# A change to a kernel

A Trainium2 kernel in Tile for eight cores. Each change is traced through the code before it is run; then its result is given, and at the end why.

## The inputs

From the reference program:

~~~python
D_MODEL = 1024
BATCH = 1
SEQ = 2048
DEPTH = 1
GRID_W = 64
CTX_LEN = 256
HEAD_DIM = 64
ATTN_WIDTH = D_MODEL // 2
N_Q_HEADS = ATTN_WIDTH // HEAD_DIM
N_KV_HEADS = N_Q_HEADS // 4
Q_PER_KV = N_Q_HEADS // N_KV_HEADS
KV_WIDTH = N_KV_HEADS * HEAD_DIM
WINDOW = 128
BLOCK = 128
ROPE_BASE = 10000.0
RWKV_WIDTH = D_MODEL // 2
RWKV_HEAD_DIM = 64
RWKV_HEADS = RWKV_WIDTH // RWKV_HEAD_DIM
DECAY_LORA = 32
ICLR_LORA = 32
GATE_LORA = 96
RWKV_IN_WIDTH = 3 * RWKV_WIDTH + DECAY_LORA + ICLR_LORA + GATE_LORA
SHORT_CONV = 3
N_BRANCHES = 2
IN_WIDTH = ATTN_WIDTH + 2 * KV_WIDTH + RWKV_IN_WIDTH + N_BRANCHES * D_MODEL
D_FF = 4 * D_MODEL
N_MOD = 6
NORM_EPS = 1e-6
LNX_EPS = 1e-5 * RWKV_HEAD_DIM
IN_SPLITS = [ATTN_WIDTH, ATTN_WIDTH + KV_WIDTH, ATTN_WIDTH + 2 * KV_WIDTH,
             ATTN_WIDTH + 2 * KV_WIDTH + RWKV_IN_WIDTH]
kernel_name = "hybrid_gqa_rwkv7_dit_block"
_drawn_inputs = setup_float32
def setup_float32(seed: int = 0) -> dict:
    key = jax.random.key(0)
    ks = iter(jax.random.split(key, 32))
    def nrm(shape, s):
        return jax.random.normal(next(ks), shape, jnp.float32) * s
    D = D_MODEL
    L = DEPTH
    conv_base = jnp.asarray([0.25, 1.0, 0.25], jnp.float32)[None, :, None]
    return {
        "x": nrm((BATCH, SEQ, D), 1.0),
        "c": nrm((BATCH, D), 1.0),
        "ctx": nrm((BATCH, CTX_LEN, D), 1.0),
        "c_ctx": nrm((D,), 1.0),
        "w_ada": nrm((L, D, N_MOD * D), 0.5 * D ** -0.5),
        "b_ada": nrm((L, N_MOD * D), 0.02),
        "norm1_g": 1.0 + nrm((L, D), 0.05),
        "w_in": nrm((L, D, IN_WIDTH), D ** -0.5),
        "sink": nrm((L, N_Q_HEADS), 0.5),
        "conv_w": conv_base + nrm((L, SHORT_CONV, RWKV_IN_WIDTH), 0.05),
        "decay_w0": nrm((L, 2, RWKV_WIDTH), 0.5),
        "decay_w2": nrm((L, 2, DECAY_LORA, RWKV_WIDTH), DECAY_LORA ** -0.5),
        "iclr_a0": nrm((L, 2, RWKV_WIDTH), 0.5),
        "iclr_a2": nrm((L, 2, ICLR_LORA, RWKV_WIDTH), ICLR_LORA ** -0.5),
        "gate_g2": nrm((L, GATE_LORA, RWKV_WIDTH), GATE_LORA ** -0.5),
        "k_k": 1.0 + nrm((L, RWKV_WIDTH), 0.1),
        "k_a": 1.0 + nrm((L, RWKV_WIDTH), 0.1),
        "r_k": nrm((L, RWKV_HEADS, RWKV_HEAD_DIM), 0.1),
        "lnx_w": 1.0 + nrm((L, RWKV_WIDTH), 0.05),
        "lnx_b": nrm((L, RWKV_WIDTH), 0.02),
        "w_branch_attn": nrm((L, ATTN_WIDTH, D), ATTN_WIDTH ** -0.5),
        "w_branch_rwkv": nrm((L, RWKV_WIDTH, D), RWKV_WIDTH ** -0.5),
        "w_out": nrm((L, D, D), D ** -0.5),
        "norm2_g": 1.0 + nrm((L, D), 0.05),
        "w_mlp_up": nrm((L, D, D_FF), D ** -0.5),
        "w_mlp_down": nrm((L, D_FF, D), D_FF ** -0.5),
        "norm_f_g": 1.0 + nrm((D,), 0.05),
    }
def setup_float32(seed=0):
    import zlib
    import numpy as np
    out = dict(_drawn_inputs(seed))
    spreads = {}
    factors = {'ctx': 5.159,
     'norm1_g': 3.713,
     'sink': 8.0,
     'decay_w0': 3.491,
     'decay_w2': 3.727,
     'k_k': 200.0,
     'k_a': 3.036,
     'lnx_w': 64.0,
     'lnx_b': 200.0,
     'norm2_g': 8.0}
    for name, (base, spread) in spreads.items():
        noise = np.random.default_rng([zlib.crc32(name.encode()), seed]).standard_normal(out[name].shape)
        drawn = base * np.exp(spread * noise) if base else spread * noise
        out[name] = jnp.asarray(drawn.astype(out[name].dtype))
    for name, factor in factors.items():
        out[name] = (out[name] * factor).astype(out[name].dtype)
    return out
def setup_inputs():
    return {k: jnp.asarray(v).astype(jnp.bfloat16) for k, v in setup_float32(0).items()}
~~~

## The kernel

This version passes the check below. Parts that the changes do not touch are left out, as marked.

~~~python
import numpy as np
import concourse.bass as bass
from concourse import mybir
from concourse.kernels.custom_comms.mesh import tile_mesh_allgather_device, tile_mesh_alltoall_device
F32 = mybir.dt.float32
BF = mybir.dt.bfloat16
ALU = mybir.AluOpType
AF = mybir.ActivationFunctionType
AXX = mybir.AxisListType.X
PSUM = bass.MemoryType.PSUM
GRP = [list(range(8))]
ALL8 = ("core_a", "core_b", "hbm")
C0 = 19.4
DEC = float(np.exp(-0.5) / 2)
NEG = -30000.0
STAG = 3
def input_shard_spec():
    return {
        "x": (None, ALL8, None),
        "ctx": (None, ALL8, None),
        "decay_w0": (None, None, ALL8),
        "decay_w2": (None, None, None, ALL8),
# ... lines 23 to 30 left out
def _bf16(a):
    import ml_dtypes
    return np.ascontiguousarray(np.asarray(a, np.float32).astype(ml_dtypes.bfloat16))
def _consts():
    i = np.arange(128)
    ident = np.eye(128, dtype=np.float32)
    J, I = i[:, None], i[None, :]
# ... lines 38 to 40 left out
    m1 = np.concatenate([mf, mr], 0)
# ... lines 42 to 76 left out
def _nbytes(shape, dt):
    n = 4 if dt == F32 else 2
    for s in shape[1:]:
        n *= s
    return n
def kernel(tc, ins, outs):
    nc = tc.nc
    out = outs[0]
    TS, TT, STT = nc.vector.tensor_scalar, nc.vector.tensor_tensor, nc.vector.scalar_tensor_tensor
    PTT, PTS = nc.gpsimd.tensor_tensor, nc.gpsimd.tensor_scalar
    MM, TR = nc.tensor.matmul, nc.tensor.transpose
    ACT = nc.scalar.activation
    ld = nc.sync.dma_start
    g = nc.gpsimd.dma_start
    VC = nc.vector.tensor_copy
    def AC(out, in_):
        nc.scalar.copy(out=out, in_=in_)
# ... lines 94 to 98 left out
    P = tc.alloc_tile_pool(name="persist", bufs=1)
    A = tc.alloc_tile_pool(name="arena", bufs=1)
    def pt(shape, dt, name):
        return P.tile(shape, dt, name=name)
    hs = [slice(0, 64), slice(64, 128)]
    class Reg:
        def __init__(self, start_kb):
            self.o = int(start_kb * 1024)
        def __call__(self, shape, dt, name, bufs=1):
            n = (_nbytes(shape, dt) + 31) // 32 * 32
            o = self.o
            self.o += n * bufs
            def make():
                return A.tile(shape, dt, name=name, tag=name, bufs=bufs, offset=o)
            return make
    def one(reg, shape, dt, name):
        return reg(shape, dt, name)()
# ... lines 116 to 120 left out
    PR = one(rX, [32, 128], BF, "PR")
# ... lines 122 to 128 left out
    xnTB = one(rH, [128, 8, 128], BF, "xnTB")
    halo = one(rH, [128, 8, 256], BF, "halo")
    mallA = one(rH, [2, 8, 2, 128], BF, "mallA")
    rZ = Reg(160)
    wada = one(rZ, [128, 8, 6, 128], BF, "wada")
    rZ.o += 8192
    mrow = one(rZ, [2, 6, 128], BF, "mrow")
# ... lines 136 to 139 left out
    K = pt([128, cpacked.shape[1]], BF, "K")
    ko = [0]
    def kc(n):
        ko[0] += n
        return K[:, ko[0] - n : ko[0]]
# ... lines 145 to 148 left out
    PN = one(rX, [8, 128], BF, "PN")
    nc.vector.memset(PR[:], 0.0)
    ld(out=xt[:, 0], in_=xv[0])
    ld(out=xc[:], in_=ins["ctx"][0])
    ld(out=xt[:, 1], in_=xv[1])
# ... lines 154 to 157 left out
    la(out=PN[:], in_=ins["norm1_g"][0].rearrange("(k p) -> k p", p=128))
    pid = nc.partition_id()
    wa = ins["w_ada"][0].rearrange("(p k) (j c) -> p k j c", k=8, j=6)
    for j in (0, 1):
        ld(out=wada[:, :, j], in_=wa[:, :, j, bass.ds(pid * 128, 128)])
    bview = ins["b_ada"][:].rearrange("o (j c) -> o j c", j=6)
    ld(out=bada[:], in_=bview[:, :, bass.ds(pid * 128, 128)])
    w_in = ins["w_in"][0].rearrange("(k p) n -> p k n", p=128)
    for j, o in enumerate((768, 768 + 512, 768 + 1024)):
        ld(out=wown[:, :, j * 64 : j * 64 + 64], in_=w_in[:, :, bass.ds(pid * 64 + o, 64)])
    nc.gpsimd.tensor_copy(out=wown[0:1, 0, 192:193], in_=xt[0:1, 1, 0:1])
    ld(out=wown[:, :, 192:256], in_=w_in[:, :, 2304:2368])
    nc.gpsimd.tensor_copy(out=PR[0:32, 0:128], in_=xt[0:32, 1, 0:128])
    ld(out=PR[0:1, :], in_=ins["decay_w0"][:].rearrange("o d c -> o (d c)"))
    ld(out=PR[1:2, :], in_=ins["iclr_a0"][:].rearrange("o d c -> o (d c)"))
    cw = ins["conv_w"][0]
    ld(out=PR[5:8, 0:64], in_=cw[:, bass.ds(pid * 64, 64)])
    ld(out=PR[5:8, 64:128], in_=cw[:, bass.ds(pid * 64 + 512, 64)])
    ld(out=PR[8:11, 0:64], in_=cw[:, bass.ds(pid * 64 + 1024, 64)])
    ld(out=PR[8:11, 64:128], in_=cw[:, 1536:1600])
    ld(out=PR[2:3, 0:64], in_=ins["k_k"][:, :])
    ld(out=PR[3:4, 0:64], in_=ins["k_a"][:, :])
    ld(out=PR[4:5, 0:64], in_=ins["r_k"][0])
    ld(out=PR[11:14, 0:96], in_=cw[:, 1600:1696])
    ld(out=PR[24:32, :], in_=ins["norm2_g"][0].rearrange("(k p) -> k p", p=128))
    zW = pt([128, 128], BF, "zW")
    aW = pt([128, 128], BF, "aW")
    nc.gpsimd.memset(zW[:], 0.0)
    nc.gpsimd.memset(aW[:], 0.0)
    for d in range(2):
        ld(out=zW[64:96, d * 64 : d * 64 + 64], in_=ins["decay_w2"][0, d])
        ld(out=aW[96:128, d * 64 : d * 64 + 64], in_=ins["iclr_a2"][0, d])
    ss = pt([128, 4], F32, "ss")
    nc.vector.memset(ss[:], 1.0)
    mhalf = pt([128, 4], F32, "mhalf")
    nc.gpsimd.memset(mhalf[:], -0.5)
    ones2 = pt([1, 2], BF, "ones2")
    nc.vector.memset(ones2[:], 1.0)
    rmask = pt([128, 512], F32, "rmask")
    nc.gpsimd.memset(rmask[:], 1.0)
    nc.gpsimd.memset(rmask[:].rearrange("p (t c) -> p t c", c=64)[:, :, 0:1], 0.0)
    rstd = pt([128, 4], F32, "rstd")
    ACT(out=ss[0:1, 3:4], in_=ss[0:1, 3:4], func=AF.Tanh)
    dcol = pt([128, 12], F32, "dcol")
    nc.gpsimd.memset(dcol[0:64, 6:7], C0)
    nc.gpsimd.memset(dcol[64:128, 6:7], -C0)
    nc.gpsimd.memset(dcol[0:64, 7:8], -C0)
    nc.gpsimd.memset(dcol[64:128, 7:8], C0)
    rkc = pt([128, 2], BF, "rkc")
    nc.gpsimd.memset(rkc[:, 1:2], 0.5)
    PS0 = tc.alloc_tile_pool(name="ps0", bufs=2, space=PSUM)
    STT(out=junk[:, 0], in0=xt[:, 0], scalar=1.0, in1=xt[:, 0], op0=ALU.mult, op1=ALU.mult, accum_out=ss[:, 0:1])
    ACT(out=junk[0:32, 1], in_=xc[:], func=AF.Square, accum_out=ss[0:32, 2:3])
    ACT(out=junk[:, 1], in_=xt[:, 1], func=AF.Square, accum_out=ss[:, 1:2])
    for a, b in ((0, 1), (2, 3), (1, 2)):
        PTS(out=rstd[:, a:b], in0=ss[:, a:b], scalar1=1.0 / 1024, scalar2=1e-6, op0=ALU.mult, op1=ALU.add)
        PTT(out=rstd[:, a:b], in0=rstd[:, a:b], in1=mhalf[:, a:b], op=ALU.pow)
    TS(out=xn[:, 0], in0=xt[:, 0], scalar1=rstd[:, 0:1], scalar2=None, op0=ALU.mult)
    TS(out=xcn[:], in0=xc[:], scalar1=rstd[0:32, 2:3], scalar2=None, op0=ALU.mult)
    def sendA(kt):
        pst = PS0.tile([128, 4, 160], BF, name="pstA", tag="pst")
# ... lines 219 to 224 left out
        if kt == 0:
            VC(out=xnTA[:, kt : kt + 4], in_=pst[:])
        else:
            nc.scalar.copy(out=xnTA[0:1, kt, 0:1], in_=mrow[0:1, 0, 0:1])
            AC(xnTA[:, kt : kt + 4], pst[:])
        tile_mesh_allgather_device(tc, hallA[kt // 4][:], xnTA[:, kt : kt + 4], "R p k n -> S p R k n", replica_groups=GRP, stream=f"h{kt // 4}")
    sendA(0)
    cbf = cb[:].rearrange("p j k -> p (j k)")
    ACT(out=th0[:], in_=cbf, func=AF.Tanh, scale=0.5)
    TS(out=th0[:], in0=th0[:], scalar1=0.5, scalar2=0.5, op0=ALU.mult, op1=ALU.add)
    TT(out=sc[:].rearrange("p j k -> p (j k)"), in0=th0[:], in1=cbf, op=ALU.mult)
    def modrows(pm, j0, j1):
        n = (j1 - j0) * 128
        MM(pm, lhsT=ones2[:], rhs=bada[:, j0:j1, :].rearrange("p j c -> p (j c)"), start=True, stop=False)
        for kt in range(8):
            MM(pm, lhsT=sc[:, :, kt], rhs=wada[:, kt, j0:j1, :], start=False, stop=kt == 7)
        AC(mrow[:, j0:j1, :].rearrange("p j c -> p (j c)"), pm)
    pm0 = PS0.tile([2, 512], F32, name="pm", tag="pm", bufs=1)
# ... lines 243 to 246 left out
    for kt in range(0, 8, 4):
        pst = PS0.tile([128, 4, 128], BF, name="pstB", tag="pst")
# ... lines 249 to 253 left out
    tile_mesh_allgather_device(tc, hallB[:], xnTB[:], "R p k n -> S p R k n", replica_groups=GRP, stream="h2")
    lnw = pt([128, 2, 4, 64], BF, "lnw")
    sinkb = pt([128, 8], BF, "sinkb")
    flg = pt([128, 2], F32, "flg")
# ... lines 258 to 261 left out
    pn = PS0.tile([128, 8], BF, name="pn", tag="pst")
# ... lines 263 to 266 left out
    pc = PS0.tile([128, 2, 8, 2], F32, name="pc", tag="pst")
# ... lines 268 to 273 left out
    def scalecol(jj, gc):
        for q in range(2):
            STT(out=mc[:, jj, :, q], in0=mc[:, jj, :, q], scalar=1.0, in1=gc, op0=ALU.add, op1=ALU.mult)
    scalecol(1, cn1[:])
    pb = PS0.tile([128, 2, 2], F32, name="pb", tag="pst")
    for gr in range(2):
        for kt in range(8):
# ... lines 281 to 283 left out
    for kt in range(8):
        TS(out=wlat[:, kt], in0=wown[:, kt], scalar1=mc[:, 1, kt, 0:1], scalar2=None, op0=ALU.mult)
        ACT(out=wctx[:, kt], in_=wown[:, kt], func=AF.Copy, scale=mc[:, 1, kt, 1:2])
    PS0.release()
    SP_ = tc.alloc_tile_pool(name="pss", bufs=1, space=PSUM)
    AP_ = tc.alloc_tile_pool(name="psa", bufs=2, space=PSUM)
    M = tc.alloc_tile_pool(name="psm", bufs=4, space=PSUM)
    def mps(name, dt=F32, shape=None):
        return M.tile(shape or [128, 512], dt, name=name, tag="m")
    def aps(name, dt=F32, shape=None):
        return AP_.tile(shape or [128, 512], dt, name=name, tag="a")
    rU = Reg(0)
    uRK = one(rU, [128, 2308], BF, "uRK")
    uV = one(rU, [128, 2308], BF, "uV")
    rQ = Reg(36)
    hm = one(rQ, [128, 8, 768], BF, "hm")
    wqkv = one(rQ, [128, 8, 768], BF, "wqkv")
    whg = one(rQ, [128, 8, 96], BF, "whg")
    wgm = rQ([128, 8, 2, 128], BF, "wg", bufs=2)
    for u in (uRK, uV):
        nc.gpsimd.memset(u[:, 0:1], 0.0)
        nc.gpsimd.memset(u[:, 257:259], 0.0)
        nc.gpsimd.memset(u[:, 2307:2308], 0.0)
    def pjmm(pj, gr, which, q, k0, k1):
        n = 256 if which == "c" else 512
        for kt in range(k0, k1):
            if which == "c":
                rhs = hallA[kt // 4][:, :, kt % 4, 0:32]
            elif which == 0:
                rhs = hallA[kt // 4][:, 4 * q : 4 * q + 4, kt % 4, 32:160]
            else:
                rhs = hallB[:, 4 * q : 4 * q + 4, kt, :]
            MM(pj[:, 0:n], lhsT=(wctx if which == "c" else wlat)[:, kt, gr * 128 : gr * 128 + 128], rhs=rhs, start=kt == 0, stop=kt == 7)
    def pjout(pj, gr, which, q):
        u = (uRK, uV)[gr]
        if which == "c":
            dst, src, b = u[:, 1:257], pj[:, 0:256], bown[:, gr, 1:2]
        else:
            dst = u[:, 259:2307].rearrange("p (r t c) -> p r t c", r=8, t=2)[:, 4 * q : 4 * q + 4, which, :]
            src, b = pj[:].rearrange("p (r c) -> p r c", c=128), bown[:, gr, 0:1]
        if gr == 0:
            ACT(out=dst, in_=src, func=AF.Identity, bias=b)
        else:
            TS(out=dst, in0=src, scalar1=b, scalar2=None, op0=ALU.add)
    def proj(which, q):
        for gr in range(2):
            pj = mps("pj")
            pjmm(pj, gr, which, q, 0, 8)
            pjout(pj, gr, which, q)
    rK = Reg(70)
    KR = one(rK, [128, 36, 2, 64], BF, "KR")
    BE = one(rK, [128, 2304], BF, "BE")
    KH = one(rK, [128, 2304], BF, "KH")
    Bt = one(rK, [128, 2304], BF, "Bt")
    rW = Reg(9.25)
    wk = {}
    def wt(shape, dt, name, bufs=1, reg=rW):
        if name not in wk:
            wk[name] = reg(shape, dt, name, bufs=bufs)
        return wk[name]()
    n2s = pt([128, 36], F32, "n2s")
    bon = pt([128, 18], F32, "bon")
    Pst = pt([128, 36], F32, "Pst")
    rord = [3, 2, 1, 0] + list(range(35, 3, -1))
    rpos = {c: n for n, c in enumerate(rord)}
    v64 = lambda ap: ap.rearrange("p (t c) -> p t c", c=64)
    def prep(t0, n, uo):
        nt, tl = n // 64, t0 // 64
        s = slice(t0, t0 + n)
        def conv(d0, u):
            p = mps("pcv")
            for t in range(3):
                MM(p[:, 0:n], lhsT=dg[:, d0 + t], rhs=u[:, uo + t - 1 : uo + t - 1 + n], start=t == 0, stop=t == 2)
            return p
        pB = conv(6, uV)
        AC(out=Bt[:, s], in_=pB[:, 0:n])
        ACT(out=Bt[64:96, s], in_=pB[64:96, 0:n], func=AF.Tanh)
        pz = mps("pz")
        MM(pz[:, 0:n], lhsT=zW[:], rhs=Bt[:, s], start=True, stop=True)
        lw = wt([128, 512], F32, "lw", 2)
        ACT(out=lw[:, 0:n], in_=pz[:, 0:n], func=AF.Tanh, scale=0.5, bias=dcol[:, 0:1])
        pa = mps("pa")
        MM(pa[:, 0:n], lhsT=aW[:], rhs=Bt[:, s], start=True, stop=True)
        tha = wt([128, 512], BF, "tha", 2)
        ACT(out=tha[:, 0:n], in_=pa[:, 0:n], func=AF.Tanh, scale=0.5, bias=dcol[:, 1:2])
        U = wt([128, 512], F32, "U", 2)
        nc.gpsimd.memset(v64(U[64:128, 0:n])[:, :, 0:1], 0.0)
        TS(out=U[0:64, 0:n], in0=lw[0:64, 0:n], scalar1=-DEC, scalar2=-DEC, op0=ALU.mult, op1=ALU.add)
        TS(out=v64(U[64:128, 0:n])[:, :, 1:64], in0=v64(lw[64:128, 0:n])[:, :, 0:63], scalar1=DEC, scalar2=DEC, op0=ALU.mult, op1=ALU.add)
        nc.vector.tensor_tensor_scan(out=U[:, 0:n], data0=rmask[:, 0:n], data1=U[:, 0:n], initial=0.0, op0=ALU.mult, op1=ALU.add)
        TS(out=lw[:, 0:n], in0=lw[:, 0:n], scalar1=-DEC, scalar2=-DEC, op0=ALU.mult, op1=ALU.add)
        yield
        PTT(out=lw[:, 0:n], in0=U[:, 0:n], in1=lw[:, 0:n], op=ALU.subtract)
        er = wt([128, 512], BF, "er", 2)
        eb = wt([128, 512], BF, "eb", 2)
        ek = wt([128, 512], BF, "ek", 2)
        ACT(out=eb[:, 0:n], in_=U[:, 0:n], func=AF.Exp, scale=-1.0, bias=dcol[:, 7:8])
        ACT(out=er[:, 0:n], in_=U[:, 0:n], func=AF.Exp, bias=dcol[:, 6:7])
        fa = wt([128, 512], BF, "fa", 2)
        fb = wt([128, 512], BF, "fb", 2)
        TS(out=fa[:, 0:n], in0=tha[:, 0:n], scalar1=dcol[:, 3:4], scalar2=dcol[:, 4:5], op0=ALU.mult, op1=ALU.add)
        TS(out=fb[:, 0:n], in0=tha[:, 0:n], scalar1=dcol[:, 5:6], scalar2=dcol[:, 5:6], op0=ALU.mult, op1=ALU.add)
        yield
        pM3 = conv(3, uRK)
        SQ = wt([128, 512], BF, "SQ", 2)
        ACT(out=SQ[:, 0:n], in_=pM3[:, 0:n], func=AF.Square, scale=dcol[:, 2:3])
        ACT(out=ek[:, 0:n], in_=lw[:, 0:n], func=AF.Exp, bias=dcol[:, 6:7])
        W = wt([128, 512], BF, "W", 2)
        TT(out=W[:, 0:n], in0=pM3[:, 0:n], in1=eb[:, 0:n], op=ALU.mult)
        STT(out=KR[:, tl : tl + nt, 0, :], in0=v64(pM3[:, 0:n]), scalar=dcol[:, 2:3], in1=v64(ek[:, 0:n]), op0=ALU.mult, op1=ALU.mult)
        pM1 = conv(0, uRK)
        TT(out=KR[:, tl : tl + nt, 1, :], in0=v64(pM1[:, 0:n]), in1=v64(er[:, 0:n]), op=ALU.mult)
        yield
        PTT(out=BE[:, s], in0=W[:, 0:n], in1=fb[:, 0:n], op=ALU.mult)
        TT(out=KH[:, s], in0=W[:, 0:n], in1=fa[:, 0:n], op=ALU.mult)
        pn2 = mps("pn2", shape=[128, 32])
        for t in range(nt):
            for h in range(2):
                MM(pn2[h * 64 : h * 64 + 64, t : t + 1], lhsT=SQ[:, t * 64 : t * 64 + 64], rhs=rkc[:, 1:2], start=True, stop=True)
        TS(out=n2s[:, tl : tl + nt], in0=pn2[:, 0:nt], scalar1=1e-24 / 65536, scalar2=None, op0=ALU.max)
        nc.vector.reciprocal(out=n2s[:, tl : tl + nt], in_=n2s[:, tl : tl + nt])
        ACT(out=Pst[0:64, tl : tl + nt], in_=v64(U[:, 0:n])[0:64, :, 63], func=AF.Exp)
        Pt = wt([128, 8], F32, "Pt", 2)
        ACT(out=Pt[64:128, 0:nt], in_=v64(lw[:, 0:n])[64:128, :, 63], func=AF.Exp, scale=-1.0)
        for c in range(nt):
            m = rpos[tl + c]
            if m > 0:
                nc.gpsimd.tensor_copy(out=Pst[64:128, m - 1 : m], in_=Pt[64:128, c : c + 1])
        yield
        if t0 >= 256:
            RKF = wt([128, 512], BF, "RKF", 2)
            PTT(out=v64(RKF[:, 0:n]), in0=KR[:, tl : tl + nt, 1, :], in1=v64(KH[:, s]), op=ALU.mult)
            pbo = mps("pbo", shape=[128, 32])
            for t in range(nt // 2):
                MM(pbo[:, t : t + 1], lhsT=RKF[:, t * 128 : t * 128 + 128], rhs=rkc[:, 0:1], start=True, stop=True)
            VC(out=bon[:, tl // 2 : tl // 2 + nt // 2], in_=pbo[:, 0 : nt // 2])
        yield
    GR = [(0, 256, 1)] + [(256 + 512 * q, 512, 259 + 512 * q) for q in range(4)]
    first = [(aps("pj"), gr, "c", 0) for gr in range(2)] + [(mps("pj"), gr, 0, q) for q in range(2) for gr in range(2)]
    for k0 in (0, 4):
        for j in first:
            pjmm(*j, k0, k0 + 4)
            if k0:
                pjout(*j)
    pp = aps("pp", BF, [128, 1024])
    TR(pp[:, 0:32], PR[:], ident[0:32, 0:32])
    VC(out=cols[:], in_=pp[:, 0:32])
    VC(out=cols[64:128, 2:5], in_=pp[0:64, 2:5])
    TS(out=dcol[:, 0:2], in0=cols[:, 0:2], scalar1=0.5, scalar2=None, op0=ALU.mult)
    TS(out=dcol[:, 2:3], in0=cols[:, 2:3], scalar1=1.0 / 256, scalar2=None, op0=ALU.mult)
    TS(out=dcol[:, 3:4], in0=cols[:, 3:4], scalar1=0.5, scalar2=None, op0=ALU.mult)
    TS(out=dcol[:, 4:5], in0=cols[:, 3:4], scalar1=-0.5, scalar2=1.0, op0=ALU.mult, op1=ALU.add)
    TS(out=dcol[:, 5:6], in0=cols[:, 2:3], scalar1=-1.0 / 512, scalar2=None, op0=ALU.mult)
    VC(out=rkc[:, 0:1], in_=cols[:, 4:5])
    dg = pt([128, 9, 128], BF, "dg")
    for t in range(3):
        TS(out=dg[:, t], in0=eyer, scalar1=cols[:, 5 + t : 6 + t], scalar2=None, op0=ALU.mult)
        TS(out=dg[:, 3 + t], in0=eyek, scalar1=cols[:, 5 + t : 6 + t], scalar2=None, op0=ALU.mult)
        TS(out=dg[:, 6 + t], in0=ident, scalar1=cols[:, 8 + t : 9 + t], scalar2=None, op0=ALU.mult)
    proj(1, 0)
    pc0 = prep(*GR[0])
    next(pc0)
    next(pc0)
    proj(1, 1)
    for _ in pc0:
        pass
    def gate(ap):
        nc.gpsimd.tensor_copy(out=ap, in_=hallB[0:1, 0, 0, 0:1])
    wqd = wqkv[:, :, 0:512].rearrange("p k (j g c) -> p k j g c", g=2, j=4)
    wqs = w_in[:, :, 0:512].rearrange("p k (g j c) -> p k g j c", g=2, j=4)
    gate(wada[0:1, 0, 2, 0:1])
    gate(wqkv[0:1, 0, 512:513])
    gate(whg[0:1, 0, 0:1])
    gate(cs[0:1, 0, 0:1])
    for j in range(1, 4):
        gate(wada[0:1, 0, 2 + j, 0:1])
    for j in range(4):
        for gk in range(2):
            gate(wqd[0:1, 0, j, gk, 0:1])
    ld(out=halo[:, :, 0:128], in_=hallB[:, bass.ds((pid + 7) % 8, 1), :, :].rearrange("p o k n -> p (o k) n"))
    for i in range(2):
        ld(out=halo[:, 4 * i : 4 * i + 4, 128:256], in_=hallA[i][:, bass.ds((pid + 1) % 8, 1), :, 32:160].rearrange("p o k n -> p (o k) n"))
    for j in range(2, 6):
        ld(out=wada[:, :, j], in_=wa[:, :, j, bass.ds(pid * 128, 128)])
    ld(out=wqkv[:, :, 512:768], in_=w_in[:, :, 512:768])
    ld(out=cs[:], in_=d_cs[:, :, bass.ds(pid * 256, 512)])
    for j in range(4):
        for gk in range(2):
            ld(out=wqd[:, :, j, gk, :], in_=wqs[:, :, gk, j, :])
    ld(out=edge[:], in_=d_edge[bass.ds(pid, 1)].rearrange("o p b f -> p (o b) f"))
    ld(out=sinkb[:], in_=ins["sink"][0].partition_broadcast(128))
    ld(out=whg[:], in_=w_in[:, :, 2368:2464])
    ld(out=flg[:], in_=d_flags[:, bass.ds(pid, 1), :].rearrange("p o f -> p (o f)"))
    ld(out=gg2[:], in_=ins["gate_g2"][0])
    ld(out=lnw[:, 0, 0, :], in_=ins["lnx_w"][0].partition_broadcast(128))
    ld(out=lnw[:, 1, 0, :], in_=ins["lnx_b"][0].partition_broadcast(128))
    for w in (1, 2):
        nc.gpsimd.tensor_copy(out=lnw[:, :, w : 2 * w, :], in_=lnw[:, :, 0:w, :])
    for kt in range(8):
        s1, h1 = mc[:, 1, kt, 0:1], mc[:, 0, kt, 0:1]
        TS(out=hm[:, kt, 128:256], in0=xnTA[:, kt, 32:160], scalar1=s1, scalar2=h1, op0=ALU.mult, op1=ALU.add)
        TS(out=hm[:, kt, 256:384], in0=xnTB[:, kt], scalar1=s1, scalar2=h1, op0=ALU.mult, op1=ALU.add)
        TS(out=hm[:, kt, 512:768].rearrange("p (r n) -> p r n", n=32), in0=hallA[kt // 4][:, :, kt % 4, 0:32], scalar1=mc[:, 1, kt, 1:2], scalar2=mc[:, 0, kt, 1:2], op0=ALU.mult, op1=ALU.add)
        PTS(out=hm[:, kt, 0:128], in0=halo[:, kt, 0:128], scalar1=s1, scalar2=h1, op0=ALU.mult, op1=ALU.add)
        PTS(out=hm[:, kt, 384:512], in0=halo[:, kt, 128:256], scalar1=s1, scalar2=h1, op0=ALU.mult, op1=ALU.add)
    xr = pt([128, 4, 512], BF, "xr")
    g1 = pt([128, 1024], BF, "g1")
    g2 = pt([128, 512], BF, "g2")
    def modrest():
        pm = aps("pm2")
        modrows(pm[0:2, :], 2, 6)
        mallB = one(Reg(164), [2, 8, 4, 128], BF, "mallB")
        tile_mesh_allgather_device(tc, mallB[:].rearrange("p r j c -> p r (j c)"), mrow[:, 2:6, :].rearrange("p j c -> p (j c)"), "R p c -> S p R c", replica_groups=GRP, stream="m")
        pc = aps("pc2", shape=[128, 2, 8, 2])
        for jj, j in enumerate((1, 2)):
            for r in range(8):
                MM(pc[:, jj, r, :], lhsT=mallB[:, r, j, :], rhs=ident[0:2, 0:2], start=True, stop=True)
        VC(out=mc[:, 2:4], in_=pc[:])
        scalecol(3, cols[:, 24:32])
        for hf in range(2):
            pg = aps("pg")
            MM(pg[:], lhsT=sel[0:2, :], rhs=mallB[:, hf * 4 : hf * 4 + 4, 0, :], start=True, stop=True)
            ACT(out=g1[:, hf * 512 : hf * 512 + 512], in_=pg[:], func=AF.Copy, scale=0.5)
        pg = aps("pg")
        for hf in range(2):
            MM(pg[hs[hf]], lhsT=sel[0:2, 0:64], rhs=mallB[:, hf * 4 : hf * 4 + 4, 3, :], start=True, stop=True)
        AC(g2[:], pg[:])
    rS = Reg(92.5)
    rW2 = Reg(128.5)
    rT = Reg(173.5)
    rT2 = Reg(125.5)
    late = {}
    def w2(shape, dt, name):
        if name not in late:
            late[name] = one(rW2, shape, dt, name)
        return late[name]
    def st_(shape, dt, name, bufs):
        return wt(shape, dt, name, bufs, rS)
    def at_(shape, dt, name, bufs):
        return wt(shape, dt, name, bufs, rT)
    v4 = lambda ap: ap.rearrange("p (c n) -> p c n", c=4)
    def solve(u, par):
        MTN = w2([128, 36, 128], BF, "MTN")
        YK = w2([128, 2048], BF, "YK")
        Y0 = w2([128, 16, 64], BF, "Y0")
        BV = w2([128, 16, 64], BF, "BV")
        lat = u > 0
        n = 128 if lat else 64
        ca = 4 * u
        cs64 = lambda c: slice((ca + c) * 64, (ca + c) * 64 + 64)
        ev = (lambda out, in_: VC(out=out, in_=in_)) if par else (lambda out, in_: AC(out, in_))
        ev2 = (lambda out, in_: AC(out, in_)) if par else (lambda out, in_: VC(out=out, in_=in_))
        SC = st_([128, 4, 256], BF, "SC", 4)
        TK = st_([128, 4, 320], BF, "TK", 4)
# ... lines 538 to 551 left out
        for c in range(4):
            for kk in range(3):
                for d in range(2):
                    src = KR[hs[d], ca + c, 0, :] if kk == 0 else (KH if kk == 1 else BE)[hs[d], cs64(c)]
                    TR(pT[hs[d], c, kk * 64 : kk * 64 + 64], src, ident[hs[d], hs[d]])
        for b in range(2):
            pv = pss[b][:].rearrange("p (c n) -> p c n", c=2)
            for c in (2 * b, 2 * b + 1):
                STT(out=SC[:, c, 0:n], in0=pv[:, c % 2, 0:n], scalar=n2s[:, ca + c : ca + c + 1], in1=mask2[:, 0:n], op0=ALU.mult, op1=ALU.mult)
            TT(out=SC[:, 2 * b : 2 * b + 2, 128 : 128 + n], in0=pv[:, :, 128 : 128 + n], in1=mask2.rearrange("p (c n) -> p c n", c=2)[:, :, 128 : 128 + n], op=ALU.mult)
        AC(out=TK[:, :, 64:256], in_=pT[:])
        VC(out=TK[:, :, 256:320], in_=pV[:])
        for c in range(4):
            TS(out=TK[:, c, 192:256], in0=TK[:, c, 192:256], scalar1=n2s[:, ca + c : ca + c + 1], scalar2=None, op0=ALU.mult)
        TTt = st_([128, 256], BF, "TTt", 9)
        PTT(out=v4(TTt[:]), in0=SC[:, :, 0:64], in1=v4(id4), op=ALU.add)
        yield
        pA = mps("pA", BF, [128, 256])
# ... lines 570 to 573 left out
        for c in range(4):
            for d in range(2):
                MM(pbv[hs[d], c * 64 : c * 64 + 64], lhsT=SC[hs[d], c, 128:192], rhs=TK[hs[d], c, 256:320], start=True, stop=True)
        Am = st_([128, 256], BF, "Am", 3)
        ev(Am[:], pA[:])
        ev2(TK[:, :, 0:64], v4(pbv[:, 0:256]))
        yield
        Pm = [Am[:, c * 64 : c * 64 + 64] for c in range(4)]
        PTm = [SC[:, c, 0:64] for c in range(4)]
        def tstep(Tb, Tm, Pp):
# ... lines 584 to 591 left out
            if par:
                TT(out=Tn[:], in0=p[:, 0:256], in1=Tb[:], op=ALU.add)
            else:
                AC(Tn[:], p[:, 0:256])
            return Tn
        for lvl in range(4):
# ... lines 598 to 603 left out
                        MM(pw[hs[d], 256 + c * 64 : 320 + c * 64], lhsT=Pm[c][hs[d]], rhs=PTm[c][hs[d]], start=True, stop=True)
            if lvl > 0:
                TTt = tstep(TTt, TTt, Pm)
            PW = st_([128, 512], BF, "PW", 6)
            w = 512 if lvl < 3 else 256
            AC(PW[:, 0:w], pw[:, 0:w])
            Pm = [PW[:, c * 64 : c * 64 + 64] for c in range(4)]
            PTm = [PW[:, 256 + c * 64 : 320 + c * 64] for c in range(4)]
            yield
        T3 = TTt
        for _ in range(3):
            TTt = tstep(T3, TTt, Pm)
            yield
        pz = mps("pzz")
        for c in range(4):
            for d in range(2):
                MM(pz[hs[d], c * 128 : c * 128 + 128], lhsT=TTt[hs[d], c * 64 : c * 64 + 64], rhs=TK[hs[d], c, 0:128], start=True, stop=True)
        Z = st_([128, 4, 128], BF, "Z", 3)
        ev(Z[:], v4(pz[:]))
        yield
        po = mps("po")
        for c in range(4):
            for d in range(2):
                o = po[hs[d], c * 128 : c * 128 + 64]
                MM(o, lhsT=ident[hs[d], hs[d]], rhs=ident[hs[d], hs[d]], start=True, stop=False)
                MM(o, lhsT=Z[hs[d], c, 64:128], rhs=TK[hs[d], c, 192:256], start=False, stop=True)
            for d in range(2):
                o = po[hs[d], c * 128 + 64 : c * 128 + 128]
                MM(o, lhsT=TK[hs[d], c, 192:256], rhs=Z[hs[d], c, 0:64], start=True, stop=False)
                MM(o, lhsT=TK[hs[d], c, 128:192], rhs=TK[hs[d], c, 256:320], start=False, stop=True)
        ev2(MTN[:, ca : ca + 4], v4(po[:]))
        if lat:
            i0 = 2 * (u - 1)
            py = mps("py")
            for c in range(4):
                for d in range(2):
                    o = py[hs[d], c * 64 : c * 64 + 64]
                    MM(o, lhsT=ident[hs[d], hs[d]], rhs=KR[hs[d], ca + c, 1, :], start=True, stop=False)
                    MM(o, lhsT=Z[hs[d], c, 64:128], rhs=SC[hs[d], c, 64:128], start=False, stop=True)
            for c in range(4):
                o = py[hs[c % 2], 256 + (c // 2) * 64 : 320 + (c // 2) * 64]
                MM(o, lhsT=SC[:, c, 192:256], rhs=TK[:, c, 256:320], start=True, stop=False)
                MM(o, lhsT=SC[:, c, 64:128], rhs=Z[:, c, 0:64], start=False, stop=True)
            ev(YK[:, (u - 1) * 256 : u * 256], py[:, 0:256])
            ev(Y0[:, i0 : i0 + 2].rearrange("p t c -> p (t c)"), py[:, 256:384])
            for d in range(2):
                nc.gpsimd.tensor_copy(out=BV[hs[d], i0 : i0 + 2], in_=TK[hs[d], d:4:2, 256:320])
            for t in range(2):
                PTS(out=BV[:, i0 + t], in0=BV[:, i0 + t], scalar1=bon[:, i0 + t + 2 : i0 + t + 3], scalar2=None, op0=ALU.mult)
            PTT(out=BV[:, i0 : i0 + 2], in0=BV[:, i0 : i0 + 2], in1=lnw[:, 1, 0:2], op=ALU.add)
        yield
    def scan(n):
        GY = w2([128, 36, 64], BF, "GY")
        Gs = w2([128, 36, 64], BF, "Gs")
        MTN = late["MTN"]
        if n == 0:
            nc.vector.memset(Gs[:, 0], 0.0)
        f, r = n, rord[n]
        if n < 35:
            ps = mps("pscan")
            for d, c in ((0, f), (1, r)):
                MM(ps[hs[d], 0:64], lhsT=ident[hs[d], hs[d]], rhs=MTN[hs[d], c, 64:128], start=True, stop=False)
            for d, c in ((0, f), (1, r)):
                MM(ps[hs[d], 0:64], lhsT=MTN[hs[d], c, 0:64], rhs=Gs[hs[d], n], start=False, stop=True)
            TS(out=Gs[:, n + 1], in0=ps[:, 0:64], scalar1=Pst[:, n : n + 1], scalar2=None, op0=ALU.mult)
        if f >= 4:
            nc.gpsimd.tensor_copy(out=GY[0:64, f], in_=Gs[0:64, n])
            nc.gpsimd.tensor_copy(out=GY[64:128, r], in_=Gs[64:128, n])
    def yout(ua):
        YK, GY, Y0, BV = late["YK"], late["GY"], late["Y0"], late["BV"]
        ysend = w2([128, 8, 2, 64], BF, "ysend")
        us = (ua, 9 - ua)
        ps = mps("pyo", shape=[128, 4, 64])
        for q, u in enumerate(us):
            i0 = 2 * (u - 1)
            MM(ps[:, 2 * q : 2 * q + 2], lhsT=ident, rhs=Y0[:, i0 : i0 + 2], start=q == 0, stop=False)
        for q, u in enumerate(us):
            for c in range(4):
                MM(ps[hs[c % 2], 2 * q + c // 2], lhsT=YK[:, (u - 1) * 256 + c * 64 : (u - 1) * 256 + c * 64 + 64], rhs=GY[:, 4 * u + c], start=False, stop=q == 1 and c >= 2)
        st = at_([128, 4, 6], F32, "st", 2)
        mv = at_([128, 4, 4], F32, "mv", 2)
        for t in range(4):
            nc.vector.bn_stats(out=st[:, t], in_=ps[:, t])
        for t in range(4):
            nc.vector.bn_aggr(out=mv[:, t, 0:2], in_=st[:, t])
        TS(out=mv[:, :, 2], in0=mv[:, :, 1], scalar1=64e-5, scalar2=None, op0=ALU.add)
        PTT(out=mv[:, :, 3], in0=mv[:, :, 2], in1=mhalf[:], op=ALU.pow)
        yn = at_([128, 4, 64], BF, "yn", 1)
        for t in range(4):
            TS(out=yn[:, t], in0=ps[:, t], scalar1=mv[:, t, 0:1], scalar2=mv[:, t, 3:4], op0=ALU.subtract, op1=ALU.mult)
        TT(out=yn[:], in0=yn[:], in1=lnw[:, 0], op=ALU.mult)
        for q, u in enumerate(us):
            TT(out=ysend[:, u - 1], in0=yn[:, 2 * q : 2 * q + 2], in1=BV[:, 2 * (u - 1) : 2 * u], op=ALU.add)
    qT = w2([128, 4, 256], BF, "qT")
    kT = w2([128, 768], BF, "kT")
    vT = w2([128, 6, 128], BF, "vT")
    yaT = w2([128, 4, 256], BF, "yaT")
    def background():
        def rope(dst, src, c0, n):
            ps = aps("prope")
            MM(ps[:, 0:n], lhsT=rot, rhs=src, start=True, stop=True)
            t1 = wt([128, 512], BF, "rp1", 1, rT2)
            t2 = wt([128, 512], BF, "rp2", 1, rT2)
            TT(out=t2[:, 0:n], in0=ps[:, 0:n], in1=cs[:, 1, c0 : c0 + n], op=ALU.mult)
            PTT(out=t1[:, 0:n], in0=src, in1=cs[:, 0, c0 : c0 + n], op=ALU.mult)
            PTT(out=dst, in0=t1[:, 0:n], in1=t2[:, 0:n], op=ALU.add)
        pk = aps("pk")
        for kt in range(8):
            MM(pk[:], lhsT=wqkv[:, kt, 512:640], rhs=hm[:, kt, 0:512], start=kt == 0, stop=kt == 7)
        kraw = at_([128, 512], BF, "kraw", 1)
        AC(out=kraw[:], in_=pk[:])
        yield
        pk = aps("pk2")
        for kt in range(8):
            MM(pk[:, 0:256], lhsT=wqkv[:, kt, 512:640], rhs=hm[:, kt, 512:768], start=kt == 0, stop=kt == 7)
        AC(out=kT[:, 512:768], in_=pk[:, 0:256])
        rope(kT[:, 0:512], kraw[:], 0, 512)
        yield
        for b in range(6):
            pv = aps("pv")
            for kt in range(8):
                MM(pv[:, 0:128], lhsT=hm[:, kt, b * 128 : b * 128 + 128], rhs=wqkv[:, kt, 640:768], start=kt == 0, stop=kt == 7)
            AC(out=vT[:, b], in_=pv[:, 0:128])
            if b % 2:
                yield
        for j in range(4):
            pq = aps("pq")
            for kt in range(8):
                MM(pq[:, 0:256], lhsT=wqkv[:, kt, j * 128 : j * 128 + 128], rhs=hm[:, kt, 128:384], start=kt == 0, stop=kt == 7)
            qraw = at_([128, 256], BF, "qraw", 2)
            ACT(out=qraw[:], in_=pq[:, 0:256], func=AF.Copy, scale=0.125)
            yield
            rope(qT[:, j], qraw[:], 128, 256)
# ... lines 737 to 740 left out
        for kt in range(8):
            MM(phg[0:96, 0:258], lhsT=whg[:, kt], rhs=hm[:, kt, 127:385], start=kt == 0, stop=kt == 7)
        uhg = at_([96, 258], F32, "uhg", 1)
        AC(out=uhg[:], in_=phg[0:96, 0:258])
        PTS(out=uhg[:, 0:1], in0=uhg[:, 0:1], scalar1=flg[0:96, 0:1], scalar2=None, op0=ALU.mult)
        PTS(out=uhg[:, 257:258], in0=uhg[:, 257:258], scalar1=flg[0:96, 1:2], scalar2=None, op0=ALU.mult)
        chg = at_([96, 256], F32, "chg", 1)
        TS(out=chg[:], in0=uhg[:, 0:256], scalar1=cols[0:96, 11:12], scalar2=None, op0=ALU.mult)
        for t in (1, 2):
            STT(out=chg[:], in0=uhg[:, t : t + 256], scalar=cols[0:96, 11 + t : 12 + t], in1=chg[:], op0=ALU.mult, op1=ALU.add)
        ACT(out=chg[:], in_=chg[:], func=AF.Tanh, scale=0.5)
        sg = at_([96, 256], BF, "sg", 1)
        TS(out=sg[:], in0=chg[:], scalar1=0.5, scalar2=0.5, op0=ALU.mult, op1=ALU.add)
# ... lines 754 to 762 left out
        def loadg(mo):
            wg = wgm()
            for a in range(2):
                ld(out=wg[:, :, a, :], in_=wgl[:, :, a, mo, :])
            return wg
        wgs = []
        def gatemm(mo):
            wg = wgs[mo]
            pg = aps("pgl")
            for a in range(2):
                for kt in range(8):
                    MM(pg[:, a * 256 : a * 256 + 256], lhsT=wg[:, kt, a, :], rhs=hm[:, kt, 128:384], start=kt == 0, stop=kt == 7)
                    if kt == 3:
                        yield
                if a == 0:
                    yield
            thas[mo] = at_([128, 256], BF, "tha_", 2)
            ACT(out=thas[mo][:], in_=pg[:, 0:256], func=AF.Tanh, scale=0.5)
            ACT(out=thg[:, mo], in_=pg[:, 256:512], func=AF.Tanh, scale=0.5)
            if mo + 2 < 8:
                wgs.append(loadg(mo + 2))
        def scores(b, j, gk):
# ... lines 785 to 788 left out
            ps = SP_.tile([128, 1024], F32, name="pS", tag="s")
# ... lines 790 to 796 left out
            Pm = at_([128, 640], BF, "Pm", 2)
            ACT(out=Pm[:], in_=ps[:, 0:640], func=AF.Exp, bias=mx[:, 1:2], accum_out=mx[:, 2:3])
            ACT(out=mx[:, 3:4], in_=sinkb[:, hq : hq + 1], func=AF.Exp, bias=mx[:, 1:2])
            TT(out=mx[:, 2:3], in0=mx[:, 2:3], in1=mx[:, 3:4], op=ALU.add)
            nc.vector.reciprocal(out=mx[:, 2:3], in_=mx[:, 2:3])
            TS(out=Pm[:], in0=Pm[:], scalar1=mx[:, 2:3], scalar2=None, op0=ALU.mult)
            return Pm
        def ptrans(Pm, gk):
            pP = aps("pP", BF, [128, 640])
            for kb in range(5):
                TR(pP[:, kb * 128 : kb * 128 + 128], Pm[:, kb * 128 : kb * 128 + 128], ident)
            PTt = at_([128, 640], BF, "PTt", 2)
            AC(out=PTt[:], in_=pP[:])
            return PTt
        def pvmm(PTt, b, j, gk):
            r = hs[gk]
            po_ = aps("pav")
            for kb in range(5):
                vb = b + kb if kb < 3 else 4 + kb - 3
                MM(po_[:, 0:128], lhsT=vT[:, vb, :], rhs=PTt[:, kb * 128 : kb * 128 + 128], start=kb == 0, stop=kb == 4)
            VC(out=yaT[r, j, b * 128 : b * 128 + 128], in_=po_[r, 0:128])
# ... lines 818 to 839 left out
        for mo in range(8):
# ... lines 841 to 844 left out
            for j in range(4):
                MM(pma[:, 0:256], lhsT=wba[:, j, mo * 128 : mo * 128 + 128], rhs=yaT[:, j], start=j == 0, stop=j == 3)
            STT(out=mA[:, mo], in0=thas[mo][:], scalar=1.0, in1=pma[:, 0:256], op0=ALU.add, op1=ALU.mult)
            yield
    bg = background()
    bgdone = [False]
    def stepbg(k=1):
        for _ in range(k):
            if next(bg, "end") == "end":
                bgdone[0] = True
                return
    solved = set()
    state = {"n": 0, "y": []}
    def scans(k):
        for _ in range(k):
            n = state["n"]
            if n < 36 and n // 4 in solved and rord[n] // 4 in solved:
                scan(n)
                for u in range(1, 5):
                    if 39 - 4 * u == n:
                        state["y"].append(u)
                state["n"] += 1
    def youts():
        if state["y"]:
            yout(state["y"].pop(0))
    preps = [(g, prep(*GR[g])) for g in (1, 4, 2, 3)]
    running, ready = [], {0}
    ugroup = {u: (0 if u == 0 else (u + 1) // 2) for u in range(9)}
    order = [0, 1, 8, 2, 7, 3, 6, 4, 5]
    active = []
# ... lines 875 to 877 left out
    while order or active:
# ... lines 879 to 882 left out
        for gi, q in running:
            if next(q, "end") == "end":
                ready.add(gi)
            else:
                nxt.append((gi, q))
        running = nxt
        if not preps and not running and not loaded:
# ... lines 890 to 900 left out
            for hf in range(2):
                nc.gpsimd.tensor_copy(out=xr[hf * 64 : hf * 64 + 1, 0, 0:1], in_=wo[hf * 64 : hf * 64 + 1, 0, 0:1])
            for hf in range(2):
                ld(out=xr[hf * 64 : hf * 64 + 64], in_=ins["x"][0].rearrange("(p t) c -> t p c", t=64)[:, :, hf * 512 : hf * 512 + 512])
# ... lines 905 to 909 left out
        for u, q in active:
            if next(q, "end") == "end":
                solved.add(u)
            else:
                nxt.append((u, q))
        active = nxt
# ... lines 916 to 921 left out
    while state["n"] < 36 or state["y"] or wsc:
# ... lines 923 to 927 left out
        if wsc and state["n"] >= 20:
            kt, hf = wsc.pop(0)
            c = slice(hf * 512, hf * 512 + 512)
            PTT(out=wo[:, kt, c], in0=wo[:, kt, c], in1=g1[:, c], op=ALU.mult)
    ysend = late["ysend"]
    yrecv = one(Reg(126), [128, 8, 2, 64], BF, "yrecv")
# ... lines 934 to 939 left out
    for f8 in range(8):
        wu = one(rC1 if f8 < 4 else rC2, [128, 8, 512], BF, f"wu{f8}")
        nc.gpsimd.tensor_copy(out=wu[0:1, 0, 0:1], in_=yrecv[0:1, 0, 0, 0:1])
        ld(out=wu[:], in_=wup[:, :, f8 * 512 : f8 * 512 + 512])
# ... lines 944 to 961 left out
    def rnorm(src, i, mh):
        jk = jkt()
        ACT(out=jk[:], in_=src, func=AF.Square, accum_out=ssh[:, i : i + 1])
        pf = SP_.tile([128, 512], F32, name="pf", tag="s")
        MM(pf[:, 0:1], lhsT=fold[:], rhs=ssh[:, i : i + 1], start=True, stop=True)
        TS(out=rs[:, i : i + 1], in0=pf[:, 0:1], scalar1=1.0 / 1024, scalar2=1e-6, op0=ALU.mult, op1=ALU.add)
        PTT(out=rs[:, i + 8 : i + 9], in0=rs[:, i : i + 1], in1=mh, op=ALU.pow)
        return rs[:, i + 8 : i + 9]
# ... lines 970 to 972 left out
        py = mps("pyr", BF)
# ... lines 974 to 988 left out
    def outproj(p):
        pw = mps("pwo")
        for kt in range(8):
            for hf in range(2):
                MM(pw[hs[hf]], lhsT=mT[:, kt, tk64(p)], rhs=wo[:, kt, hf * 512 : hf * 512 + 512], start=kt == 0, stop=kt == 7)
        TT(out=x1[:, p], in0=pw[:], in1=xr[:, p], op=ALU.add)
        r = rnorm(x1[:, p], p, mhalf[:, 0:1])
        xns[p] = xn2t()
        ACT(out=xns[p][:], in_=x1[:, p], func=AF.Copy, scale=r)
    def norm2T(p):
        pT = mps("pT2", BF, [128, 4, 128])
        for cc in range(4):
            TR(pT[:, cc], xns[p][:, cc * 128 : cc * 128 + 128], ident)
        for cc in range(4):
            for hf in range(2):
                kt = 4 * hf + cc
                o, i = h2T[:, kt, tk64(p)], pT[:, cc, hs[hf]]
                if cc % 2:
                    ACT(out=o, in_=i, func=AF.Identity, scale=mc[:, 3, kt, 0:1], bias=mc[:, 2, kt, 0:1])
                else:
                    TS(out=o, in0=i, scalar1=mc[:, 3, kt, 0:1], scalar2=mc[:, 2, kt, 0:1], op0=ALU.mult, op1=ALU.add)
# ... lines 1010 to 1043 left out
        ld(out=gF[hs[hf]], in_=ins["norm_f_g"][hf * 512 : hf * 512 + 512].partition_broadcast(64))
# ... lines 1045 to 1050 left out
        ld(out=wd[:], in_=wdn[:, 2 * f2 : 2 * f2 + 2])
# ... lines 1052 to 1073 left out
        STT(out=of[:], in0=x1[:, p], scalar=r, in1=gF[:], op0=ALU.mult, op1=ALU.mult)
# ... lines 1075 to 1084 left out
~~~

## The check

Each version is built for the chip and then run in the instruction-level simulator with its race detector on. The run must end, and the outputs must be finite and agree with the reference within bounds. A version can fail by a data race, a semaphore race, a deadlock, NaN or inf, wrong values, a read of memory that it has not written, or a refusal by the build. The simulator fills memory that was never written with NaN and refuses most reads of bytes that still belong to an earlier tile. Tile gives a tile its slot at its first write; tiles of one tag take their slots in the order in which the code first writes them, while other ready work may be reordered; a deadlock over slots is found when the kernel is built.

## Change 1, to the kernel above

~~~diff
--- before.py
+++ after.py
@@ -403,12 +403,10 @@
         TS(out=n2s[:, tl : tl + nt], in0=pn2[:, 0:nt], scalar1=1e-24 / 65536, scalar2=None, op0=ALU.max)
         nc.vector.reciprocal(out=n2s[:, tl : tl + nt], in_=n2s[:, tl : tl + nt])
         ACT(out=Pst[0:64, tl : tl + nt], in_=v64(U[:, 0:n])[0:64, :, 63], func=AF.Exp)
-        Pt = wt([128, 8], F32, "Pt", 2)
-        ACT(out=Pt[64:128, 0:nt], in_=v64(lw[:, 0:n])[64:128, :, 63], func=AF.Exp, scale=-1.0)
-        for c in range(nt):
-            m = rpos[tl + c]
-            if m > 0:
-                nc.gpsimd.tensor_copy(out=Pst[64:128, m - 1 : m], in_=Pt[64:128, c : c + 1])
+        m1 = rpos[tl] - 1
+        m0 = m1 - nt + 1
+        lo = 1 if m0 < 0 else 0
+        ACT(out=Pst[64:128, m0 + lo : m1 + 1], in_=v64(lw[:, 0:n])[64:128, ::-1, 63][:, lo:], func=AF.Exp, scale=-1.0)
         yield
         if t0 >= 256:
             RKF = wt([128, 512], BF, "RKF", 2)
@@ -451,25 +449,24 @@
         nc.gpsimd.tensor_copy(out=ap, in_=hallB[0:1, 0, 0, 0:1])
     wqd = wqkv[:, :, 0:512].rearrange("p k (j g c) -> p k j g c", g=2, j=4)
     wqs = w_in[:, :, 0:512].rearrange("p k (g j c) -> p k g j c", g=2, j=4)
-    gate(wada[0:1, 0, 2, 0:1])
     gate(wqkv[0:1, 0, 512:513])
-    gate(whg[0:1, 0, 0:1])
     gate(cs[0:1, 0, 0:1])
-    for j in range(1, 4):
-        gate(wada[0:1, 0, 2 + j, 0:1])
     for j in range(4):
         for gk in range(2):
             gate(wqd[0:1, 0, j, gk, 0:1])
     ld(out=halo[:, :, 0:128], in_=hallB[:, bass.ds((pid + 7) % 8, 1), :, :].rearrange("p o k n -> p (o k) n"))
     for i in range(2):
         ld(out=halo[:, 4 * i : 4 * i + 4, 128:256], in_=hallA[i][:, bass.ds((pid + 1) % 8, 1), :, 32:160].rearrange("p o k n -> p (o k) n"))
-    for j in range(2, 6):
-        ld(out=wada[:, :, j], in_=wa[:, :, j, bass.ds(pid * 128, 128)])
+    for j in range(4):
+        nc.gpsimd.tensor_copy(out=wada[0:1, 0, 2 + j, 0:1], in_=halo[0:1, 0, 128 * (j // 2) : 128 * (j // 2) + 1])
+    nc.gpsimd.tensor_copy(out=whg[0:1, 0, 0:1], in_=halo[0:1, 0, 128:129])
     ld(out=wqkv[:, :, 512:768], in_=w_in[:, :, 512:768])
     ld(out=cs[:], in_=d_cs[:, :, bass.ds(pid * 256, 512)])
     for j in range(4):
         for gk in range(2):
             ld(out=wqd[:, :, j, gk, :], in_=wqs[:, :, gk, j, :])
+    for j in range(2, 6):
+        ld(out=wada[:, :, j], in_=wa[:, :, j, bass.ds(pid * 128, 128)])
     ld(out=edge[:], in_=d_edge[bass.ds(pid, 1)].rearrange("o p b f -> p (o b) f"))
     ld(out=sinkb[:], in_=ins["sink"][0].partition_broadcast(128))
     ld(out=whg[:], in_=w_in[:, :, 2368:2464])
@@ -479,12 +476,13 @@
     ld(out=lnw[:, 1, 0, :], in_=ins["lnx_b"][0].partition_broadcast(128))
     for w in (1, 2):
         nc.gpsimd.tensor_copy(out=lnw[:, :, w : 2 * w, :], in_=lnw[:, :, 0:w, :])
+    nc.gpsimd.tensor_copy(out=hm[0:1, 7, 0:1], in_=uV[0:1, 2306:2307])
     for kt in range(8):
         s1, h1 = mc[:, 1, kt, 0:1], mc[:, 0, kt, 0:1]
         TS(out=hm[:, kt, 128:256], in0=xnTA[:, kt, 32:160], scalar1=s1, scalar2=h1, op0=ALU.mult, op1=ALU.add)
         TS(out=hm[:, kt, 256:384], in0=xnTB[:, kt], scalar1=s1, scalar2=h1, op0=ALU.mult, op1=ALU.add)
         TS(out=hm[:, kt, 512:768].rearrange("p (r n) -> p r n", n=32), in0=hallA[kt // 4][:, :, kt % 4, 0:32], scalar1=mc[:, 1, kt, 1:2], scalar2=mc[:, 0, kt, 1:2], op0=ALU.mult, op1=ALU.add)
-        PTS(out=hm[:, kt, 0:128], in0=halo[:, kt, 0:128], scalar1=s1, scalar2=h1, op0=ALU.mult, op1=ALU.add)
+        ACT(out=hm[:, kt, 0:128], in_=halo[:, kt, 0:128], func=AF.Identity, scale=s1, bias=h1)
         PTS(out=hm[:, kt, 384:512], in0=halo[:, kt, 128:256], scalar1=s1, scalar2=h1, op0=ALU.mult, op1=ALU.add)
     xr = pt([128, 4, 512], BF, "xr")
     g1 = pt([128, 1024], BF, "g1")
@@ -646,11 +644,9 @@
                 MM(o, lhsT=SC[:, c, 64:128], rhs=Z[:, c, 0:64], start=False, stop=True)
             ev(YK[:, (u - 1) * 256 : u * 256], py[:, 0:256])
             ev(Y0[:, i0 : i0 + 2].rearrange("p t c -> p (t c)"), py[:, 256:384])
-            for d in range(2):
-                nc.gpsimd.tensor_copy(out=BV[hs[d], i0 : i0 + 2], in_=TK[hs[d], d:4:2, 256:320])
             for t in range(2):
-                PTS(out=BV[:, i0 + t], in0=BV[:, i0 + t], scalar1=bon[:, i0 + t + 2 : i0 + t + 3], scalar2=None, op0=ALU.mult)
-            PTT(out=BV[:, i0 : i0 + 2], in0=BV[:, i0 : i0 + 2], in1=lnw[:, 1, 0:2], op=ALU.add)
+                for d in range(2):
+                    STT(out=BV[hs[d], i0 + t], in0=TK[hs[d], 2 * t + d, 256:320], scalar=bon[hs[d], i0 + t + 2 : i0 + t + 3], in1=lnw[hs[d], 1, 0], op0=ALU.mult, op1=ALU.add)
         yield
     def scan(n):
         GY = w2([128, 36, 64], BF, "GY")
~~~

### Trace

1. The diff, hunk by hunk.
 - `prep`: the tile `Pt` (arena tag, `rW`, 2 bufs) and its per-chunk GpSimd copies go. One ACT now writes `Pst[64:128, m0 + lo : m1 + 1]` from `lw` read with a `::-1` chunk axis.
 - Gates: those for `wada` and `whg` now read `halo` and stand after the halo loads. The four `wada` loads move behind the `wqd` loads.
 - `hm`: a one-element GpSimd copy from `uV[0:1, 2306:2307]` into `hm[0:1, 7, 0:1]` is added. `hm[:, kt, 0:128]` moves from GpSimd to ACT.
 - `solve`: the GpSimd copies, multiply and add on `BV` become four VectorE STTs per unit.

2. `Pst` indices. `rord` is 3,2,1,0,35,...,4, so `rpos[0]=3`, `rpos[3]=0`, `rpos[35]=4`, `rpos[4]=35`. The old code put chunk c of the group at column `rpos[tl]-c-1`, skipping m = 0.
 - Group 0: tl=0, nt=4, m1=2, m0=-1, lo=1. The destination is columns 0..2. The reversed source is chunks 3,2,1,0, and after `[:, 1:]` it is 2,1,0. Chunk 2 has rpos 1 and goes to column 0; chunk 0 goes to column 2. This equals the old map.
 - Group 1: tl=4, nt=8, m1=34, m0=27, lo=0. Chunk 11 (rpos 28) goes to 27 and chunk 4 to 34.
 - Group 2: tl=12, `rpos[12]=27`, so columns 19..26.
 - Group 4: tl=28, `rpos[28]=11`, so columns 3..10; chunk 35 (rpos 4) goes to 3.
 Group 3 takes 11..18. Columns 0..34 are covered once each, and `scan` reads `Pst[:, n]` only under `if n < 35`. Column 35 of the lower half stays unwritten, as before, and unread.

3. Shapes and legality of that ACT. Is a backward step an illegal operand? `v64(lw[:, 0:n])[64:128, ::-1, 63]` is partitions 64..127, nt elements, step -64 fp32 elements, starting at chunk nt-1. Dim 0 still steps one partition per row, and only a free dim is negative. The Trainium skill's SBUF page describes an operand as a start address and step/count pairs with later dims stepping along the partition, and reports a VectorE read with a backwards step; it gives no such measurement for ScalarE. No printed line indexes with a negative step, so acceptance of `::-1` by the indexing rests on NumPy-like slicing. No line shows a refusal; this remains a residual risk. Sizes agree: group 0 is 3 against 3, the others 8 against 8. Both operands start at partition 64.

4. Timing of that write. `lw` was last written by the GpSimd subtract `PTT(out=lw[:, 0:n], ... op=ALU.subtract)`, two yields earlier, and the old ACT read the same columns at the same point. The removed GpSimd copies carried a wait on ACT for `Pt`; with `Pt` gone there is nothing left to wait for. Readers are the `scan` TS on VectorE, and Tile orders it after the ACT through the accesses to `Pst`. The neighbouring ACT writes `Pst[0:64, ...]`, different partitions. The write stands in the same `prep` segment, so it precedes the same scans in program order as before.

5. Does removing `Pt` move other tiles into one another? `wt` takes offsets from `rW` in order of first use. `Pt` took 32 bytes x 2 = 64, and only `RKF` follows it there. Sum from 9472: lw 4096, tha 2048, U 4096, er/eb/ek 6144, fa/fb 4096, SQ 2048, W 2048, RKF 2048, which is 26624, ending at 36096. `rQ` starts at 36864. `RKF` moves down 64 bytes into space that belonged to `Pt`, so nothing collides.

6. Gates. The new writers are `wada[0:1, 0, 2 + j, 0:1]` for j=0..3, reading `halo[0:1, 0, 0]` for j=0,1 and `halo[0:1, 0, 128]` for j=2,3. Who writes those bytes first? `ld(out=halo[:, :, 0:128], ...)` writes column 0, and the i=0 trip of the second load writes `halo[:, 0:4, 128:256]`. Both stand above the gates, so Tile makes the copies wait for the DMAs. The `whg` gate reads column 128 as well. Each gated byte is then overwritten: `wada[:, :, j]` for j=2..5 by its load, `whg[:]` by its load, both after the gates in the code.

7. Can that order make a cycle? The halo loads need `hallB`, `hallA` and `pid`, all produced by earlier code. The gates wait for halo; the `wada` loads wait for the gates. Nothing the halo loads need comes after the gates. `whg` is first written later than before, but its tag has one tile, and an old tenant of those bytes would have to be released by earlier instructions. Who holds that range earlier is in the lines left out. `modrest`, the reader of `wada[:, kt, 2:6]`, is defined and called after the moved loads, and `mallB` at 164 KiB is still first written after `modrows` reads `wada`.

8. The added `hm` copy. Is `uV` column 2306 written? In `pjout`, gr=1, which=1, q=1 covers r=4..7, t=1; the last element is 259 + 7*256 + 128 + 127 = 2306. `proj(1, 1)` runs above, so the byte is written. `hm[0, 7, 0]` is rewritten at kt=7 by the ACT over `hm[:, 7, 0:128]`, and no instruction reads it between. The write is now the first on `hm`; its bytes begin at 36 KiB, past `uV`, so the source survives. The tile has a single buffer and the copy depends only on earlier work.

9. ACT for `hm[:, kt, 0:128]`. Identity with scale `s1` and bias `h1` gives s1*x + h1, the same as multiply then add. `norm2T` uses Identity with `mc` columns as scale and bias, so the operand forms match existing ones. `mc[:, 0:2]` is already used as scalars by the TS lines above it. The matmuls on `hm` wait for ACT instead of GpSimd, which Tile inserts.

10. `BV`. The old copy took chunk d, d+2 for t=0,1 into partitions `hs[d]`; the new index is `2 * t + d`: t=0 gives 0,1 and t=1 gives 2,3, the same. The scalar is column `i0 + t + 2`: for u=1, 2 and 3; for u=8, i0=14, columns 16 and 17, inside 18. `lnw[hs[d], 1, 0]` replaces `lnw[:, 1, 0:2]`; the doubling copies w=1,2 made slots 0 and 1 equal, so the addend is unchanged. Only intermediate bf16 rounding disappears.

11. Hardware rules for those STTs. All operands are in SBUF, [64, 64] with a [64, 1] fp32 scalar. `in0` and `in1` both start at partition 0 or both at 64, so the unequal-quadrant hang that the Trainium skill describes for VectorE does not arise. `bon` for the unit was read at the same place before. The reader of `BV` is `yout`'s TT, called once the units are solved.

12. Weighing. The indices agree with the removed code, and the steps found no fault in the new first writers and orders. The riskiest new access is the reversed read of `lw`, closed on values by chunk 35 landing in column 3 and chunk 2 in column 0; its acceptance by the builder is the one thing not shown. No fault stands out, so the forecast is a pass.

Verdict before the run: it passes the check (chance of passing: 84 in 100).

### Result

The version passed the check.

## Why change 1 passed

A near version read memory that it had not written, or went out of bounds:

~~~text
concourse.bass_interp.WorkerFailure: Worker process crashed during simulation: 1 (exit code 1), 2 (exit code 1), 3 (exit code 1), 4 (exit code 1), 5 (exit code 1), 6 (exit code 1), 7 (exit code 1), 8 (exit code 1)
Worker 1 raised RuntimeError: Attempt to read data for sbuf tensor halo_113 (id: 19) accessed memory that's uninitialized
(The other workers' errors are in this exception's `raised`, and on stderr.)
~~~

From that version to this one:

~~~diff
--- before.py
+++ after.py
@@ -455,10 +455,10 @@
         for gk in range(2):
             gate(wqd[0:1, 0, j, gk, 0:1])
+    ld(out=halo[:, :, 0:128], in_=hallB[:, bass.ds((pid + 7) % 8, 1), :, :].rearrange("p o k n -> p (o k) n"))
+    for i in range(2):
+        ld(out=halo[:, 4 * i : 4 * i + 4, 128:256], in_=hallA[i][:, bass.ds((pid + 1) % 8, 1), :, 32:160].rearrange("p o k n -> p (o k) n"))
     for j in range(4):
         nc.gpsimd.tensor_copy(out=wada[0:1, 0, 2 + j, 0:1], in_=halo[0:1, 0, 128 * (j // 2) : 128 * (j // 2) + 1])
     nc.gpsimd.tensor_copy(out=whg[0:1, 0, 0:1], in_=halo[0:1, 0, 128:129])
-    ld(out=halo[:, :, 0:128], in_=hallB[:, bass.ds((pid + 7) % 8, 1), :, :].rearrange("p o k n -> p (o k) n"))
-    for i in range(2):
-        ld(out=halo[:, 4 * i : 4 * i + 4, 128:256], in_=hallA[i][:, bass.ds((pid + 1) % 8, 1), :, 32:160].rearrange("p o k n -> p (o k) n"))
     ld(out=wqkv[:, :, 512:768], in_=w_in[:, :, 512:768])
     ld(out=cs[:], in_=d_cs[:, :, bass.ds(pid * 256, 512)])
~~~

The easiest place to break was the new gates, which read `halo` instead of `hallB`. The copies into `wada[0:1, 0, 2 + j, 0:1]` read `halo` at 0 for j=0,1 and at 128 for j=2,3, and the `whg` copy reads 128:129. `ld(out=halo[:, :, 0:128], ...)` and the i=0 trip of `ld(out=halo[:, 4 * i : 4 * i + 4, 128:256], ...)` cover those elements, and both now stand above the copies. Tile derives a read-after-write dependency from the order in which accesses are traced, so each copy waits for its load.

In the near version the same three load lines stood below the copies. No earlier write to `halo` existed to wait for, and the run stopped with "sbuf tensor halo_113 ... accessed memory that's uninitialized". The message names the tensor, not the instruction; the five gate copies are the readers, since the move of the loads across them is all that differs.

The deciding rule comes from the code order together with the message: a read traced before the first write is not held for it. The passing kernel before the change gated on `hallB[0:1, 0, 0, 0:1]`, already written by its all-gather. Behaviour on a chip: not run.

The trace in hindsight. The forecast was right. Step 6 decided it: it asked who writes the read `halo` bytes first, and named the two loads above the copies. The result settles step 3's open doubt about `::-1` in the `lw` read: the build and simulator accepted it; a chip was not run. Recomputed: the `Pst` columns 0..2, 27..34 and 3..10, the `rW` sum 26624 ending at 36096, and `uV` column 2306 all hold. No step that the verdict rests on is false. Step 9's "wait for ACT instead of GpSimd" holds only for columns 0:128: `PTS` still writes `hm[:, kt, 384:512]`, so a matmul over `hm[:, kt, 0:512]` waits for both engines. Step 7 left the earlier tenant of the `whg` bytes to left-out lines, and step 3 rested on slicing being NumPy-like.

To carry over. When a gating copy is pointed at a different source tile, check that the load writing the very elements it reads is traced above it, because a load placed below gives the copy nothing to wait for.
